# Weight ring tracked by half chunks: loads, arrival semaphores and release counts at half-slot granularity

A Trainium2 kernel in raw Bass, reviewed for correctness before it was run.

## The reference

~~~python
import math
import jax, jax.numpy as jnp
from jax import lax
import numpy as np
D_MODEL = 1024
BATCH = 1
SEQ = 256
DEPTH = 1
HEAD_DIM = 64
N_HEADS_MOBA = D_MODEL // HEAD_DIM // 2
N_HEADS_SWA = D_MODEL // HEAD_DIM // 2
N_KV_SWA = 2
N_HEADS = N_HEADS_MOBA + N_HEADS_SWA
D_MOBA = N_HEADS_MOBA * HEAD_DIM
D_SWA_Q = N_HEADS_SWA * HEAD_DIM
D_SWA_KV = N_KV_SWA * HEAD_DIM
D_MIX = D_MOBA + D_SWA_Q
D_IN = 3 * D_MOBA + D_SWA_Q + 2 * D_SWA_KV
MOBA_BLOCK = 256
MOBA_TOPK = 3
MOBA_QCHUNK = 32
SWA_WINDOW = 128
SWA_BLOCK = 128
REL_BUCKETS = 32
REL_MAX_DIST = 1024
N_EXPERTS = 32
TOP_K = 4
D_FF = 1024
SWIGLU_LIMIT = 7.0
SWIGLU_ALPHA = 1.702
EPS = 1e-5
NEG = -1e30
kernel_name = "hymba_moba_swa_sink_moe_adaln"
def rmsnorm(x, g):
    xf = x.astype(jnp.float32)
    y = xf * lax.rsqrt(jnp.mean(xf * xf, axis=-1, keepdims=True) + EPS)
    return (y * g.astype(jnp.float32)).astype(x.dtype)
def rel_bucket(dist):
    max_exact = REL_BUCKETS // 2
    n = jnp.maximum(dist, 0)
    nf = jnp.maximum(n, 1).astype(jnp.float32)
    large = max_exact + (jnp.log(nf / max_exact) / math.log(REL_MAX_DIST / max_exact)
                         * (REL_BUCKETS - max_exact)).astype(jnp.int32)
    large = jnp.minimum(large, REL_BUCKETS - 1)
    return jnp.where(n < max_exact, n, large)
def moba_attention(q, k, v, rel_table):
    B, S, H, Dh = q.shape
    L = MOBA_BLOCK
    Sp = -(-S // L) * L
    pad = Sp - S
    if pad:
        q, k, v = [jnp.pad(a, ((0, 0), (0, pad), (0, 0), (0, 0))) for a in (q, k, v)]
    nb = Sp // L
    kbh = k.reshape(B, nb, L, H, Dh).transpose(0, 3, 1, 2, 4)
    vbh = v.reshape(B, nb, L, H, Dh).transpose(0, 3, 1, 2, 4)
    kmean = jnp.mean(kbh.astype(jnp.float32), axis=3)
    gate = jnp.einsum('bshd,bhnd->bhsn', q.astype(jnp.float32), kmean)
    qblk = jnp.arange(Sp) // L
    past = jnp.arange(nb)[None, :] < qblk[:, None]
    gate = jnp.where(past, gate, NEG)
    kk = min(MOBA_TOPK, nb)
    _, sel = lax.top_k(gate, kk)
    QC = MOBA_QCHUNK
    nc = Sp // QC
    q_all = q.reshape(B, nc, QC, H, Dh).transpose(1, 0, 2, 3, 4)
    sel_all = sel.reshape(B, H, nc, QC, kk).transpose(2, 0, 1, 3, 4)
    table_h = rel_table.T
    b_ix = jnp.arange(B)[:, None, None, None]
    h_ix = jnp.arange(H)[None, :, None, None]
    offs = jnp.arange(L)
    scale = Dh ** -0.5
    def chunk(args):
        qc, selc, ci = args
        start = ci * QC
        qpos = start + jnp.arange(QC)
        own = start // L
        kg = kbh[b_ix, h_ix, selc]
        vg = vbh[b_ix, h_ix, selc]
        s_past = jnp.einsum('bqhd,bhqjld->bhqjl', qc, kg,
                            preferred_element_type=jnp.float32) * scale
        kpos = selc[..., None] * L + offs
        s_past = s_past + table_h[h_ix[..., None], rel_bucket(qpos[:, None, None] - kpos)].astype(jnp.float32)
        valid = jnp.arange(kk) < own
        s_past = jnp.where(valid[:, None], s_past, NEG)
        kown = lax.dynamic_index_in_dim(kbh, own, axis=2, keepdims=False)
        vown = lax.dynamic_index_in_dim(vbh, own, axis=2, keepdims=False)
        s_own = jnp.einsum('bqhd,bhld->bhql', qc, kown,
                           preferred_element_type=jnp.float32) * scale
        dist_own = qpos[:, None] - (own * L + offs)[None, :]
        s_own = jnp.where(dist_own >= 0,
                          s_own + table_h[:, rel_bucket(dist_own)][None].astype(jnp.float32), NEG)
        logits = jnp.concatenate([s_past.reshape(B, H, QC, kk * L), s_own], axis=-1)
        p = jax.nn.softmax(logits, axis=-1)
        p_past = p[..., :kk * L].reshape(B, H, QC, kk, L).astype(v.dtype)
        p_own = p[..., kk * L:].astype(v.dtype)
        return (jnp.einsum('bhqjl,bhqjld->bqhd', p_past, vg)
                + jnp.einsum('bhql,bhld->bqhd', p_own, vown))
    out = lax.map(chunk, (q_all, sel_all, jnp.arange(nc)))
    return out.transpose(1, 0, 2, 3, 4).reshape(B, Sp, H, Dh)[:, :S]
def swa_attention(q, k, v, sinks, rel_table):
    B, S, Hq, Dh = q.shape
    Hkv = k.shape[2]
    G = Hq // Hkv
    W = SWA_BLOCK
    nq = S // W
    qb = q.reshape(B, nq, W, Hkv, G, Dh)
    def band(a):
        prev = jnp.pad(a, ((0, 0), (W, 0), (0, 0), (0, 0)))[:, :S]
        return jnp.concatenate([prev.reshape(B, nq, W, Hkv, Dh),
                                a.reshape(B, nq, W, Hkv, Dh)], axis=2)
    kw, vw = band(k), band(v)
    s = jnp.einsum('bnqhgd,bnkhd->bnhgqk', qb, kw,
                   preferred_element_type=jnp.float32) * Dh ** -0.5
    qi = jnp.arange(W)
    ki = jnp.arange(2 * W)
    dist = qi[:, None] + W - ki[None, :]
    kpos = jnp.arange(nq)[:, None] * W - W + ki[None, :]
    allowed = (dist >= 0) & (dist < SWA_WINDOW) & (kpos[:, None, :] >= 0)
    bias = rel_table[rel_bucket(dist)].astype(jnp.float32).transpose(2, 0, 1).reshape(Hkv, G, W, 2 * W)
    s = jnp.where(allowed[None, :, None, None], s + bias, NEG)
    sink = jnp.broadcast_to(sinks.astype(jnp.float32).reshape(Hkv, G, 1, 1), s.shape[:-1] + (1,))
    p = jax.nn.softmax(jnp.concatenate([s, sink], axis=-1), axis=-1)[..., :-1].astype(v.dtype)
    o = jnp.einsum('bnhgqk,bnkhd->bnqhgd', p, vw)
    return o.reshape(B, S, Hq, Dh)
def moe_ffn(h, w_router, b_router, w_gate_up, b_gate_up, w_down, b_down):
    B, S, D = h.shape
    t = h.reshape(B * S, D)
    logits = (t @ w_router + b_router).astype(jnp.float32)
    top_val, top_idx = lax.top_k(logits, TOP_K)
    top_w = jax.nn.softmax(top_val, axis=-1)
    combine = jnp.sum(jax.nn.one_hot(top_idx, N_EXPERTS, dtype=jnp.float32) * top_w[..., None], axis=1)
    out = jnp.zeros((B * S, D), jnp.float32)
    for e in range(N_EXPERTS):
        gu = t @ w_gate_up[e] + b_gate_up[e]
        g = jnp.minimum(gu[:, :D_FF], SWIGLU_LIMIT)
        u = jnp.clip(gu[:, D_FF:], -SWIGLU_LIMIT, SWIGLU_LIMIT)
        y = ((u + 1) * (g * jax.nn.sigmoid(SWIGLU_ALPHA * g))) @ w_down[e] + b_down[e]
        out = out + combine[:, e:e + 1] * y
    return out.astype(h.dtype).reshape(B, S, D)
def setup_inputs(seed: int = 0) -> dict:
    key = jax.random.key(seed)
    ks = jax.random.split(key, 20)
    f32 = jnp.float32
    def nrm(k, shape, s):
        return jax.random.normal(k, shape, f32) * s
    return {
        "x": nrm(ks[0], (BATCH, SEQ, D_MODEL), 1.0),
        "c": nrm(ks[1], (BATCH, D_MODEL), 1.0),
        "g_attn": 1.0 + nrm(ks[2], (DEPTH, D_MODEL), 0.02),
        "w_ada": nrm(ks[3], (DEPTH, D_MODEL, 6 * D_MODEL), 0.5 * D_MODEL ** -0.5),
        "b_ada": nrm(ks[4], (DEPTH, 6 * D_MODEL), 0.02),
        "w_in": nrm(ks[5], (DEPTH, D_MODEL, D_IN), D_MODEL ** -0.5),
        "b_in": nrm(ks[6], (DEPTH, D_IN), 0.02),
        "w_out": nrm(ks[7], (DEPTH, D_MIX, D_MODEL), D_MIX ** -0.5),
        "b_out": nrm(ks[8], (DEPTH, D_MODEL), 0.02),
        "rel_table": nrm(ks[9], (REL_BUCKETS, N_HEADS), 0.5),
        "sinks": nrm(ks[10], (DEPTH, N_HEADS_SWA), 1.0),
        "g_ffn": 1.0 + nrm(ks[11], (DEPTH, D_MODEL), 0.02),
        "w_router": nrm(ks[12], (DEPTH, D_MODEL, N_EXPERTS), D_MODEL ** -0.5),
        "b_router": nrm(ks[13], (DEPTH, N_EXPERTS), 0.01),
        "w_gate_up": nrm(ks[14], (DEPTH, N_EXPERTS, D_MODEL, 2 * D_FF), D_MODEL ** -0.5),
        "b_gate_up": nrm(ks[15], (DEPTH, N_EXPERTS, 2 * D_FF), 0.02),
        "w_down": nrm(ks[16], (DEPTH, N_EXPERTS, D_FF, D_MODEL), D_FF ** -0.5),
        "b_down": nrm(ks[17], (DEPTH, N_EXPERTS, D_MODEL), 0.02),
        "g_final": 1.0 + nrm(ks[18], (D_MODEL,), 0.02),
    }
def reference(x, c, g_attn, w_ada, b_ada, w_in, b_in, w_out, b_out, rel_table, sinks,
              g_ffn, w_router, b_router, w_gate_up, b_gate_up, w_down, b_down, g_final):
    B, S, D = x.shape
    sc = jax.nn.silu(c)
    for l in range(DEPTH):
        mod = sc @ w_ada[l] + b_ada[l]
        shift_a, scale_a, gate_a, shift_f, scale_f, gate_f = [m[:, None, :] for m in jnp.split(mod, 6, axis=-1)]
        h = rmsnorm(x, g_attn[l]) * (1 + scale_a) + shift_a
        proj = h @ w_in[l] + b_in[l]
        i0 = D_MOBA
        i1 = 2 * D_MOBA
        i2 = 3 * D_MOBA
        i3 = i2 + D_SWA_Q
        i4 = i3 + D_SWA_KV
        q_m = proj[..., :i0].reshape(B, S, N_HEADS_MOBA, HEAD_DIM)
        k_m = proj[..., i0:i1].reshape(B, S, N_HEADS_MOBA, HEAD_DIM)
        v_m = proj[..., i1:i2].reshape(B, S, N_HEADS_MOBA, HEAD_DIM)
        q_s = proj[..., i2:i3].reshape(B, S, N_HEADS_SWA, HEAD_DIM)
        k_s = proj[..., i3:i4].reshape(B, S, N_KV_SWA, HEAD_DIM)
        v_s = proj[..., i4:].reshape(B, S, N_KV_SWA, HEAD_DIM)
        o_m = moba_attention(q_m, k_m, v_m, rel_table[:, :N_HEADS_MOBA])
        o_s = swa_attention(q_s, k_s, v_s, sinks[l], rel_table[:, N_HEADS_MOBA:])
        o = jnp.concatenate([o_m.reshape(B, S, D_MOBA), o_s.reshape(B, S, D_SWA_Q)], axis=-1)
        x = x + gate_a * (o @ w_out[l] + b_out[l])
        h = rmsnorm(x, g_ffn[l]) * (1 + scale_f) + shift_f
        x = x + gate_f * moe_ffn(h, w_router[l], b_router[l], w_gate_up[l], b_gate_up[l],
                                 w_down[l], b_down[l])
    return rmsnorm(x, g_final)
_drawn_inputs = setup_inputs
def setup_inputs(seed=0):
    import zlib
    import numpy as np
    out = dict(_drawn_inputs(seed))
    spreads = {}
    factors = {'g_attn': 7.695,
     'b_in': 6.587,
     'b_out': 5.025,
     'sinks': 23.02,
     'g_ffn': 3.731,
     'b_router': 5.731,
     'b_gate_up': 8.0,
     'b_down': 42.863,
     'g_final': 8.498}
    for name, (base, spread) in spreads.items():
        noise = np.random.default_rng([zlib.crc32(name.encode()), seed]).standard_normal(out[name].shape)
        drawn = base * np.exp(spread * noise) if base else spread * noise
        out[name] = __import__('jax').numpy.asarray(drawn.astype(out[name].dtype))
    for name, factor in factors.items():
        out[name] = (out[name] * factor).astype(out[name].dtype)
    return out
~~~

## The kernel before

This version passed the check below.

Parts that the change does not touch are left out, as marked.

~~~python
from contextlib import ExitStack
import math
import concourse.bass as bass
from concourse import mybir
import numpy as np
P = 128
D = 1024
S = 256
TT = S // P
KT = D // P
DH = 64
NH = 16
NHM = 8
D_IN = 2304
NE = 32
TOPK = 4
FF = 1024
LIMIT = 7.0
ALPHA = 1.702
EPS = 1e-5
NEG = -1e30
BIG = 3.0e38
BUCKETS = 32
MAX_DIST = 1024
WINDOW = 128
SLOTS = 64
PB = 4
ROUNDS = S // SLOTS
RING = 8
CW = 512
EPB = 4
CPE = 6
ITERS = NE // EPB
HB = 4
QW = CW // 2
F32 = mybir.dt.float32
I32 = mybir.dt.int32
ALU = mybir.AluOpType
ACT = mybir.ActivationFunctionType
AX = mybir.AxisListType
SHIFT_A, SCALE_A, GATE_A, SHIFT_F, SCALE_F, GATE_F = range(6)
ADA = [("ada", part * D + half * CW) for part in (SCALE_A, SHIFT_A, GATE_A, SHIFT_F, SCALE_F, GATE_F) for half in (0, 1)]
GATE_CHUNKS = [i for i, (_, first) in enumerate(ADA) if first // D in (GATE_A, GATE_F)]
Q_M, K_M, V_M, Q_S, KV_S = [("in", CW * i) for i in range(5)]
HEAD_CHUNKS = ADA[0:4] + [Q_M, K_M, ADA[4], V_M, ADA[5], Q_S, ADA[6], KV_S,
                          ("out", 0), ADA[7], ADA[8], ("out", CW), ADA[9], ADA[10], ADA[11]]
POOL_ADA = 7, 8, 9, 11
PRE = len(HEAD_CHUNKS)
def bucket_table():
    hot = np.zeros((BUCKETS + 2, 384), np.float32)
    exact = BUCKETS // 2
    for m in range(384):
        d = 255 - m
        if d >= 0:
            if d < exact:
                b = d
            else:
                nf = np.float32(d) / np.float32(exact)
                b = exact + int(np.float32(np.log(nf)) / np.float32(math.log(MAX_DIST / exact)) * np.float32(BUCKETS - exact))
# ... lines 60 to 69 left out
def build(nc, x, vectors, w_ada, b_ada_row, w_in, b_in_row, w_out, b_out, rel_table,
          sinks, w_router, b_router, w_gate_up, b_gate_up, w_down, b_down, g_final, bucket_hot, masks,
          toeplitz, out):
    with ExitStack() as ctx:
        def sb(name, shape, dt=F32):
            return ctx.enter_context(nc.sbuf_tensor(name, shape, dt))
        def sem(name):
            return ctx.enter_context(nc.semaphore(name))
        bank = [ctx.enter_context(nc.psum_tensor(f"bank{i}", [P, 512], F32)) for i in range(8)]
# ... lines 79 to 88 left out
        VECS = 90
# ... lines 90 to 118 left out
        def piece(n):
            used[0] += n
            return late[:, used[0] - n:used[0]]
        xT_e = piece(2 * KT * 2 * SLOTS).rearrange("p (b k n) -> p b k n", b=2, k=KT)
        gate, sig, up, act = piece(512), piece(512), piece(512), piece(512)
# ... lines 124 to 131 left out
        route = piece(TT * 160).rearrange("p (t n) -> p t n", t=TT)
        combT = piece(S)[0:NE, :]
        assert used[0] <= 8704
        logit, left = route[:, :, 0:40], route[:, :, 40:76]
        top8, chosen, combine = route[:, :, 76:84], route[:, :, 84:116], route[:, :, 116:148]
        top_stat = route[:, :, 148:152]
        bdown_sb = gates[0:NE, 0, :]
        gfin = gates[:, 0, :]
        bgu = hT[:, :, :].rearrange("p k n -> p (k n)")
        chunk_in = [sem(f"chunk_in{i}") for i in range(RING)]
        chunk_used = sem("chunk_used")
        x_in, vec_in, same_in, hot_in = sem("x_in"), sem("vec_in"), sem("same_in"), sem("hot_in")
        line_out, bias_in, b_out_in = sem("line_out"), sem("bias_in"), sem("b_out_in")
        b_out_gated, b_out_added, pads = sem("b_out_gated"), sem("b_out_added"), sem("pads")
        gfin_in, result_out, wr_in = sem("gfin_in"), sem("result_out"), sem("wr_in")
        consts, line_ready, line_copied = sem("consts"), sem("line_ready"), sem("line_copied")
        dve = sem("dve")
        mod_f_ready, shift_taken = sem("mod_f_ready"), sem("shift_taken")
        pool_sum, pool_rows = sem("pool_sum"), sem("pool_rows")
        squares, first_half, roots = sem("squares"), sem("first_half"), sem("roots")
        sc_sig, sc_ready = sem("sc_sig"), sem("sc_ready")
        xn_ready, x_turned, hT_dve, hT_act = sem("xn_ready"), sem("x_turned"), sem("hT_dve"), sem("hT_act")
        mod_ready, ada_rows, ada_taken = sem("mod_ready"), sem("ada_rows"), sem("ada_taken")
        proj, proj_act, proj_dve = sem("proj"), sem("proj_act"), sem("proj_dve")
        scores, lows, exps, probs_ready = sem("scores"), sem("lows"), sem("exps"), sem("probs_ready")
        p_turned, pT_ready, o_ready, o_taken = sem("p_turned"), sem("pT_ready"), sem("o_ready"), sem("o_taken")
        mixed, x1_ready, xn1_ready, x1_turned = sem("mixed"), sem("x1_ready"), sem("xn1_ready"), sem("x1_turned")
        h2_dve, h2_act, logits_ready, top_ready = sem("h2_dve"), sem("h2_act"), sem("logits_ready"), sem("top_ready")
        top_exp, chosen_ready, places = sem("top_exp"), sem("chosen_ready"), sem("places")
# ... lines 161 to 163 left out
        picks, gathered, xT_ready = sem("picks"), sem("gathered"), sem("xT_ready")
        gate_cut, is_ready = sem("gate_cut"), sem("is_ready")
        sig_ready, act_ready = sem("sig_ready"), sem("act_ready")
        dve_e = sem("dve_e")
        act_turned, actT_ready, y_ready = sem("act_turned"), sem("actT_ready"), sem("y_ready")
        g_turned, gT_ready, scattered = sem("g_turned"), sem("gT_ready"), sem("scattered")
        moe_done, x2_ready, fin_ready = sem("moe_done"), sem("x2_ready"), sem("fin_ready")
        block = ctx.enter_context(nc.Block())
        G, U, T, Y = bank[4], bank[5], bank[6], bank[7]
        def wait_chunk(eng, n, it=None):
            landed = 16 * (n // RING + 1)
            eng.wait_ge(chunk_in[n % RING], landed if it is None else it * (16 * EPB * CPE // RING) + landed)
        def chunk_no(kind):
            return HEAD_CHUNKS.index(kind)
        JOB_CHUNK = [chunk_no(kind) for kind in (Q_M, K_M, V_M, Q_S, KV_S)]
        OUT_STEPS = {10: 0, 11: 1, 12: 2, 13: 3, 15: 4, 17: 5}
        job_bank = (bank[0], bank[1], bank[2], bank[3]) * 2 + (bank[6], bank[7])
        mixer_bank = (bank[5], bank[4]), (bank[0], bank[1])
        gate_bank = {4: bank[5], 5: bank[5], 10: bank[3], 11: bank[6]}
        turned = (bank[4], bank[6]), (bank[7], bank[5])
        X1_ORDER = ((0, 0), (0, 1), (1, 0), (1, 1))
        X2_ORDER = ((0, 0), (1, 0), (0, 1), (1, 1))
        def job_signal(job):
            return (chunk_used if job % 2 else proj), 1
        def wait_job(eng, job):
            if job % 2:
                eng.wait_ge(chunk_used, JOB_CHUNK[job // 2] + 1)
            else:
                eng.wait_ge(proj, job // 2 + 1)
        def wait_experts(eng, it, e, chunks):
            eng.wait_ge(chunk_used, it * (EPB * CPE) + (PRE + CPE * e + chunks))
        def all_rounds(eng, body):
            with eng.Fori(0, ITERS) as p:
                body(p, p)
            eng.wait_ge(routed, 1)
            busiest = eng.value_load(peak[0:1, 0:1], min_val=1, max_val=S)
            with eng.If(busiest > SLOTS):
                with eng.Fori(1, (busiest + (SLOTS - 1)) // SLOTS) as r:
                    with eng.Fori(0, ITERS) as p:
                        body(r * ITERS + p, p)
            return (busiest + (SLOTS - 1)) // SLOTS * ITERS
        def head_of(h):
            return h if h < NHM else NHM + (h - NHM) // 2 + 4 * (h % 2)
        @block.sync
        def _(sp):
            for t in range(TT):
                sp.dma_start(x_rows[:, t, :], x[t * P:(t + 1) * P, :]).then_inc(x_in, 16)
            sp.dma_start(col[:, 0:VECS], vectors).then_inc(vec_in, 16)
            source = {"ada": w_ada, "in": w_in, "out": w_out}
            for n, (kind, first) in enumerate(HEAD_CHUNKS):
                if n == 3:
                    sp.wait_ge(line_copied, 1)
                if (kind, first) == KV_S:
                    sp.wait_ge(line_out, 16)
                    sp.dma_start(bias[:, :, :], bass.AP(toeplitz.tensor, toeplitz.offset, [[1, P], [384, NH], [1, S]])
                                 ).then_inc(bias_in, 16)
                if n >= RING:
                    sp.wait_ge(chunk_used, n - RING + 1)
                w = min(CW, source[kind].shape[1] - first)
                sp.dma_start(ring[:, n % RING, :, 0:w],
                             source[kind][:, first:first + w].rearrange("(k p) n -> p k n", p=P)
                             ).then_inc(chunk_in[n % RING], 16)
            def load_experts(it, p):
                for e in range(EPB):
                    for j in range(CPE):
                        n = PRE + CPE * e + j
                        sp.wait_ge(chunk_used, it * (EPB * CPE) + (n - RING + 1))
                        if j < 4:
                            src = w_gate_up[bass.ds(p * EPB + e, 1), :, j * CW:(j + 1) * CW]
                        else:
                            src = w_down[bass.ds(p * EPB + e, 1), :, (j - 4) * CW:(j - 3) * CW]
                        sp.dma_start(ring[:, n % RING], src.rearrange("a (k p) n -> p (a k) n", p=P)
                                     ).then_inc(chunk_in[n % RING], 16)
            all_rounds(sp, load_experts)
            for t in range(TT):
                sp.wait_ge(fin_ready, t + 1)
                sp.dma_start(out[t * P:(t + 1) * P, :], xn_rows[:, t, :]).then_inc(result_out, 16)
            sp.wait_ge(result_out, 16 * TT)
        @block.gpsimd
        def _(pool):
            pool_steps = [0]
            def pool_ada_chunk(i):
                n = chunk_no(ADA[i])
                wait_chunk(pool, n)
                w = ring[:, n % RING]
                pool.tensor_tensor(w, w, sc_sb.unsqueeze(2).broadcast_to([P, KT, CW]), ALU.mult).then_inc(pool_sum, 1)
                for rows in (4, 2, 1):
                    pool_steps[0] += 1
                    pool.wait_ge(pool_sum, pool_steps[0])
                    pool.tensor_tensor(w[:, 0:rows], w[:, 0:rows], w[:, rows:2 * rows], ALU.add
                                       ).then_inc(pool_sum if rows > 1 else pool_rows, 1)
            pool.memset(eps, EPS).then_inc(consts, 1)
            pool.memset(ones[:, :], 1.0).then_inc(consts, 1)
            pool.wait_ge(consts, 2)
            pool.affine_select(out=ident[:, :], in_=ones[:, :], compare_op=ALU.is_equal, fill=0.0,
                               base=0, pattern=[[-1, P]], channel_multiplier=1).then_inc(consts, 1)
            pool.affine_select(out=earlier[:, :], in_=ones[:, :], compare_op=ALU.is_gt, fill=0.0,
                               base=0, pattern=[[1, P]], channel_multiplier=-1).then_inc(consts, 1)
            pool.iota(slot_no[:, :], pattern=[[1, SLOTS]], base=0, channel_multiplier=0,
                      allow_small_or_imprecise_dtypes=True).then_inc(consts, 1)
            pool.wait_ge(x_turned, 4)
            pool.dma_start(xn_rows[:, 0, :], b_out.partition_broadcast(P)).then_inc(b_out_in, 16)
# ... lines 266 to 286 left out
        def _(a):
# ... lines 288 to 309 left out
            for dst, src in ((sink_sb[:, :], sinks.partition_broadcast(P)),
                             (br_sb[:, :], b_router.partition_broadcast(P)),
                             (wr_sb[:, :, :], w_router.rearrange("(k p) n -> p k n", p=P))):
                a.dma_start(dst, src).then_inc(wr_in, 16)
            a.wait_ge(mod_ready, 1)
            for k in range(KT):
# ... lines 316 to 390 left out
            def experts(it, p):
                for e in range(EPB):
                    u, odd = divmod(e, 2)
                    a.wait_ge(gate_cut, it * EPB + (e + 1))
                    a.activation(sig, gate, ACT.Sigmoid, scale=ALPHA).then_inc(sig_ready, 1)
                    if not odd:
                        a.wait_ge(g_turned, it * 2 + (u + 1))
                        a.wait_ge(scattered, it * 2 + (u + 2))
                        a.activation(gT.rearrange("p t s n -> p (t s n)"), G[:, :], ACT.Copy).then_inc(gT_ready, 1)
                    a.wait_ge(act_turned, it * EPB + (e + 1))
                    a.activation(actT, T[:, :], ACT.Copy).then_inc(actT_ready, 1)
                    wait_experts(a, it, e, 6)
# ... lines 403 to 410 left out
        def _(v):
# ... lines 412 to 418 left out
            for t in range(TT):
                v.tensor_scalar(xn_rows[:, t, :], x_rows[:, t, :], stat[:, 6 + t:7 + t], None, ALU.mult
                                ).then_inc(xn_ready, 1)
            v.wait_ge(sc_sig, 1)
            v.tensor_tensor(sc_sb, c_sb, sc_sb, ALU.mult).then_inc(sc_ready, 1)
            v.tensor_scalar(nbq_sb[:, 0:4], bi_sb[:, 0:4], -DH ** -0.5, None, ALU.mult)
            v.tensor_scalar(nbq_sb[:, 4:8], bi_sb[:, 12:16], -DH ** -0.5, None, ALU.mult)
            def ada_chunk(i):
                n = chunk_no(ADA[i])
                wait_chunk(v, n)
                acc, w = ada_acc[i % 2], ring[:, n % RING]
                if i > 6:
                    v.wait_ge(p_turned, NH)
                elif i >= 2:
                    v.wait_ge(chunk_used, chunk_no(ADA[i - 2]) + 1)
                link(v.tensor_scalar(acc, w[:, 0, :], sc_sb[:, 0:1], None, ALU.mult))
                for k in range(1, KT - 1):
                    link(v.scalar_tensor_tensor(acc, w[:, k, :], sc_sb[:, k:k + 1], acc, ALU.mult, ALU.add))
                v.scalar_tensor_tensor(acc, w[:, KT - 1, :], sc_sb[:, KT - 1:KT], acc, ALU.mult, ALU.add
                                       ).then_inc(ada_rows, 1)
            v.wait_ge(sc_ready, 1)
            for i in range(4):
                ada_chunk(i)
            v.wait_ge(chunk_used, 4)
            link(v.tensor_tensor(mul_a, bank[4][:, 0:8], ba_sb[:, SCALE_A * KT:(SCALE_A + 1) * KT], ALU.add))
            v.tensor_tensor(add_a, bank[4][:, 8:16], ba_sb[:, SHIFT_A * KT:(SHIFT_A + 1) * KT], ALU.add)
            v.scalar_tensor_tensor(mul_a, mul_a, 1.0, ga_sb, ALU.add, ALU.mult).then_inc(mod_ready, 1)
            v.wait_ge(mod_ready, 1)
            for k in range(KT):
                if k % 4 == 0:
                    v.wait_ge(x_turned, 1 + k // 4)
                last = v.tensor_scalar(hT[:, k, 0:P], bank[k // 4][:, (k % 4) * P:(k % 4 + 1) * P],
                                       mul_a[:, k:k + 1], add_a[:, k:k + 1], ALU.mult, ALU.add)
                if k % 4 == 3:
                    last.then_inc(hT_dve, 1)
            def take_gate(i):
                v.wait_ge(chunk_used, chunk_no(ADA[i]) + 1)
                g = gates[:, i // 10, (i % 2) * CW:(i % 2 + 1) * CW]
                v.tensor_tensor(g, gate_bank[i][:, :], g, ALU.add).then_inc(ada_taken, 1)
            def take_v(job):
                wait_job(v, job)
                if job == 9:
                    for t in range(TT):
                        last = v.tensor_tensor(v_rows[:, t, 512:640], job_bank[job][:, t * P:(t + 1) * P],
                                               v_rows[:, t, 512:640], ALU.add)
                else:
                    last = v.tensor_tensor(v_rows[:, job - 4, 0:512], job_bank[job][:, :], v_rows[:, job - 4, 0:512],
                                           ALU.add)
                last.then_inc(proj_dve, 1)
            v.wait_ge(same_in, 16 * 6)
            ada_chunk(4)
            ada_chunk(5)
            take_gate(4)
            take_v(4)
            ada_chunk(6)
            take_v(5)
            take_gate(5)
            v.wait_ge(chunk_used, chunk_no(ADA[6]) + 1)
            v.tensor_tensor(add_f[:, 0:4], bank[4][:, 16:20], ba_sb[:, SHIFT_F * KT:SHIFT_F * KT + 4], ALU.add
                            ).then_inc(shift_taken, 1)
            def logits(h):
                v.wait_ge(scores, h + 1)
                if h >= PB:
                    v.wait_ge(p_turned, h - PB + 1)
                hh = head_of(h)
                for t, lo, hi, b0 in ((1, 0, 256, 0), (0, 256, 384, P)):
                    start = BIG if h < NHM else nsink_sb[:, hh - NHM:hh - NHM + 1]
                    last = v.tensor_tensor_reduce(prob[:, h % PB, lo:hi], bank[h % 2][:, lo:hi],
                                                  bias[:, hh, b0:b0 + hi - lo], 1.0, start, ALU.add, ALU.min,
                                                  lowest[:, h, t:t + 1])
                last.then_inc(lows, 1)
            def normalise(h):
# ... lines 491 to 493 left out
                link(v.reciprocal(rowsum[:, h, :], rowsum[:, h, :]))
                v.tensor_scalar(prob[:, h % PB, 0:256], prob[:, h % PB, 0:256], rowsum[:, h, 1:2], None, ALU.mult)
                v.tensor_scalar(prob[:, h % PB, 256:384], prob[:, h % PB, 256:384], rowsum[:, h, 0:1], None, ALU.mult
                                ).then_inc(probs_ready, 1)
            def take_o(blk):
# ... lines 499 to 502 left out
            v.wait_ge(wr_in, 16 * 3)
            link(v.tensor_scalar(nsink_sb[:, :], sink_sb[:, :], -1.0, None, ALU.mult))
            for h in range(NH + 4):
                if h < NH:
                    logits(h)
                if 1 <= h <= NH:
                    normalise(h - 1)
                if h >= 5 and h % 2 == 1:
                    take_o((h - 5) // 2)
                if h == 4:
                    take_v(9)
            v.wait_ge(b_out_added, TT)
            def residual(half, t):
                if t == 0:
                    v.wait_ge(mixed, half + 1)
                else:
                    v.wait_ge(chunk_used, chunk_no(("out", half * CW)) + 1)
                cols = slice(half * CW, (half + 1) * CW)
                link(v.tensor_tensor(xn_rows[:, t, cols], mixer_bank[half][t][:, :], gates[:, 0, cols], ALU.mult))
                v.tensor_tensor(x_rows[:, t, cols], x_rows[:, t, cols], xn_rows[:, t, cols], ALU.add
                                ).then_inc(x1_ready, 1)
            def normalise_rows(t):
                v.wait_ge(roots, 2 + t)
                link(v.reciprocal(stat[:, 12 + t:13 + t], stat[:, 10 + t:11 + t]))
                v.tensor_scalar(xn_rows[:, t, :], x_rows[:, t, :], stat[:, 12 + t:13 + t], None, ALU.mult
                                ).then_inc(xn1_ready, 1)
            residual(0, 0)
            residual(0, 1)
            ada_chunk(10)
            residual(1, 0)
            normalise_rows(0)
            residual(1, 1)
            v.wait_ge(chunk_used, chunk_no(ADA[9]) + 1)
            v.tensor_tensor(add_f[:, 4:8], bank[2][:, 20:24], ba_sb[:, SHIFT_F * KT + 4:(SHIFT_F + 1) * KT], ALU.add)
            link(v.tensor_tensor(mul_f, bank[2][:, 24:32], ba_sb[:, SCALE_F * KT:(SCALE_F + 1) * KT], ALU.add))
            v.scalar_tensor_tensor(mul_f, mul_f, 1.0, gf_sb, ALU.add, ALU.mult).then_inc(mod_f_ready, 1)
            normalise_rows(1)
            take_gate(10)
            v.wait_ge(mod_f_ready, 1)
            for t in range(TT):
                v.wait_ge(x1_turned, 2 * t + 1)
                for k in range(4):
# ... lines 545 to 548 left out
            for t in range(TT):
                v.wait_ge(logits_ready, t + 1)
                link(v.tensor_tensor(logit[:, t, 0:NE], bank[t][:, 0:NE], br_sb[:, :], ALU.add))
                link(v.max(top8[:, t, :], logit[:, t, 0:NE]))
                v.tensor_scalar(top_stat[:, t, 0:1], top8[:, t, 0:1], -1.0, None, ALU.mult).then_inc(top_ready, 1)
                link(v.memset(top8[:, t, TOPK:8], BIG))
                link(v.match_replace(left[:, t, :], top8[:, t, :], logit[:, t, 0:NE + 4], -BIG))
                v.tensor_tensor(chosen[:, t, :], left[:, t, 0:NE], logit[:, t, 0:NE], ALU.is_lt
                                ).then_inc(chosen_ready, 1)
            v.wait_ge(places, 1)
            first = slot_of[:, :, 0:NE]
            link(v.scalar_tensor_tensor(first, bank[2][:, 0:TT * NE].rearrange("p (t e) -> p t e", t=TT), 2.0 * S,
                                        chosen[:, :, :], ALU.add, ALU.mult))
            link(v.tensor_scalar(first, first, 2.0 * S, None, ALU.subtract))
            def pick_tokens(first):
                for t in range(TT):
                    for i in range(2):
                        last = v.tensor_scalar(pick[:, t, i * SLOTS:(i + 1) * SLOTS], slot_no[:, :],
                                               slot_of[:, t, bass.ds(first + i, 1)], None, ALU.is_equal)
                last.then_inc(picks, 1)
            def weigh_tokens(first):
                for t in range(TT):
                    for i, at in ((0, first), (1, first + 1), (2, first)):
# ... lines 572 to 585 left out
            def experts(it, p):
                for e in range(EPB):
# ... lines 588 to 594 left out
                    wait_experts(v, it, e, 2)
                    v.tensor_scalar(gate, G[:, :], LIMIT, None, ALU.min).then_inc(gate_cut, 1)
                    v.wait_ge(gate_cut, it * EPB + (e + 1))
                    v.wait_ge(sig_ready, it * EPB + (e + 1))
                    v.tensor_tensor(gate, gate, sig, ALU.mult).then_inc(dve_e, 1)
                    if odd:
# ... lines 601 to 640 left out
        def _(pe):
            pe.wait_ge(hot_in, 48)
            pe.matmul(bank[7][0:NH, 0:384], table_sb[:, :], hot_sb, start=True, stop=True).then_inc(line_ready, 1)
            pe.wait_ge(consts, 5)
            for t in range(TT):
# ... lines 646 to 655 left out
            def free_bank(job):
                if job >= 4:
                    before = job - 4
                    if before in (4, 5):
                        pe.wait_ge(proj_dve, before - 3)
                    else:
                        pe.wait_ge(proj_act, before + 1 if before < 4 else before - 1)
            def columns(n, blocks, job):
                for b0 in range(0, len(blocks), 2):
                    free_bank(job)
                    for j, w_of in enumerate(blocks[b0:b0 + 2]):
                        for k in range(KT):
                            if job == 0 and j == 0 and k == 4:
                                pe.wait_ge(hT_dve, 2)
                                pe.wait_ge(hT_act, 2)
# ... lines 671 to 673 left out
                    job += 1
                return job
            def ada_total(i):
                if i in POOL_ADA:
                    acc = ring[:, chunk_no(ADA[i]) % RING, 0]
                    pe.wait_ge(pool_rows, POOL_ADA.index(i) + 1)
                else:
                    acc = ada_acc[i % 2]
                    pe.wait_ge(ada_rows, i + 1 if i < 7 else 8)
                if i in GATE_CHUNKS:
                    if i == 5:
                        pe.wait_ge(ada_taken, 1)
                    pe.matmul(gate_bank[i][:, :], ones[:, :], acc, start=True, stop=True).then_inc(chunk_used, 1)
                else:
                    at = 4 * (i if i < 4 else i - 2)
                    for m in range(HB):
                        last = pe.matmul((bank[4] if i < 7 else bank[2])[:, at + m:at + m + 1], acc[:, m * P:(m + 1) * P],
                                         ones[:, 0:1], start=True, stop=True)
                    last.then_inc(chunk_used, 1)
            for i in range(4):
                ada_total(i)
            n = 4
            pe.wait_ge(hT_dve, 1)
            pe.wait_ge(hT_act, 1)
            for kind in HEAD_CHUNKS[n:chunk_no(KV_S)]:
                slot = ring[:, n % RING]
                if kind in ADA:
                    ada_total(ADA.index(kind))
                    n += 1
                    continue
                wait_chunk(pe, n)
                if kind in (Q_M, K_M, Q_S):
                    job = columns(n, [lambda k, m=m: slot[:, k, m * P:(m + 1) * P] for m in range(HB)], job)
                else:
                    for t in range(TT):
                        free_bank(job)
# ... lines 710 to 715 left out
            def score(h):
                if h >= 2:
                    pe.wait_ge(lows, h - 1)
                rows = slice(DH * (h % 2), DH * (h % 2) + DH)
                kb = h // 2 if h < NHM else 4
                pe.matmul(bank[h % 2][:, 0:256], qT[rows, h // 2, P:2 * P], kT[rows, kb, :], start=True, stop=True)
# ... lines 722 to 730 left out
            def values(blk):
# ... lines 732 to 737 left out
                for t in range(TT):
                    for half in range(2):
                        h = 2 * blk + half
                        v0 = h * DH if h < NHM else 512 + half * DH
                        last = pe.matmul(o[DH * half:DH * half + DH, t * P:S], v_rows[:, t, v0:v0 + DH],
                                         probT[:, half, 256 * t:256 + 128 * t], start=(t == 0), stop=(t == 1))
                        if t == 1:
                            last.then_inc(o_ready, 1)
            def kv_piece(i):
                n = chunk_no(KV_S)
                w = ring[:, n % RING]
                if i == 0:
                    wait_chunk(pe, n)
                if i < 2:
# ... lines 752 to 754 left out
                    if i == 1:
                        last.then_inc(*job_signal(8))
                else:
                    t = i - 2
                    for k in range(KT):
                        last = pe.matmul(job_bank[9][:, t * P:(t + 1) * P], hT[:, k, t * P:(t + 1) * P],
                                         w[:, k, P:2 * P], start=(k == 0), stop=(k == KT - 1))
                    if t == 1:
                        last.then_inc(*job_signal(9))
            def project(half, k, t):
                n = chunk_no(("out", half * CW))
                last = pe.matmul(mixer_bank[half][t][:, :], hT[:, k, t * P:(t + 1) * P], ring[:, n % RING, k, :],
                                 start=(k == 0), stop=(k == KT - 1))
                if k == KT - 1:
                    last.then_inc(mixed if t == 0 else chunk_used, 1)
            pe.wait_ge(proj_act, 4)
            pe.wait_ge(proj_dve, 2)
            for h in range(NH + 3):
                if h < NH:
                    score(h)
                if h == 2:
                    pe.wait_ge(proj_act, 6)
                if 2 <= h < NH + 2:
                    turn_p(h - 2)
                if h == 4:
                    pe.wait_ge(proj_act, 7)
                if h >= 4 and h % 2 == 0:
                    values((h - 4) // 2)
                if h < 4:
                    kv_piece(h)
                if h in OUT_STEPS:
                    k = OUT_STEPS[h]
                    if k == 0:
                        wait_chunk(pe, chunk_no(("out", 0)))
                        pe.wait_ge(ada_taken, 2)
                        pe.wait_ge(shift_taken, 1)
# ... lines 791 to 798 left out
            ada_total(8)
            wait_chunk(pe, chunk_no(("out", CW)))
            for t in range(TT):
                for k in range(KT):
# ... lines 803 to 827 left out
            pe.matmul(bank[3][:, 0:NE], ones[:, :], chosen[:, 0, :], start=True, stop=False)
            pe.matmul(bank[3][:, 0:NE], ones[:, :], chosen[:, 1, :], start=False, stop=True).then_inc(places, 1)
            total = [[bank[2 * t + half] for half in range(2)] for t in range(TT)]
            def half_columns(rows, first, half):
                return rows[:, first:first + 2 * CW].rearrange("p (c h n) -> p h c n", c=2, h=2)[:, half]
            def gather():
                for k in range(KT):
# ... lines 835 to 846 left out
                if not stop:
                    last.then_inc(scattered, 1)
            def products(e, it, g, to, second_half):
                odd = e % 2
                for half in range(2):
                    pe.matmul(to[half * SLOTS:(half + 1) * SLOTS, :], is_expert[:, e % 2, :],
                              half_columns(bgu, g * FF, half), start=True, stop=False)
                for c in range(2):
                    n = PRE + CPE * e + 2 * g + c
                    wait_chunk(pe, n, it)
                    for k in range(KT):
                        if c == 0 and k == 4 and second_half is not None:
                            pe.wait_ge(xT_ready, second_half)
                        for half in range(2):
                            last = pe.matmul(to[half * SLOTS:(half + 1) * SLOTS, c * QW:(c + 1) * QW],
                                             xT_e[:, e // 2 % 2, k, odd * SLOTS:(odd + 1) * SLOTS],
                                             ring[:, n % RING, k, half * QW:(half + 1) * QW],
                                             start=False, stop=(c == 1 and k == KT - 1))
                    last.then_inc(chunk_used, 1)
            def experts(it, p):
                for e in range(EPB):
                    u, odd = divmod(e, 2)
                    first = PRE + CPE * e
                    pe.wait_ge(is_ready, it * EPB + (e + 1))
                    half_of_xT = 2 * (it * 2 + u)
                    if not odd:
                        pe.wait_ge(xT_ready, half_of_xT + 1)
                    products(e, it, 0, G, None if odd else half_of_xT + 2)
                    pe.wait_ge(y_ready, it * EPB + (e + 1))
                    if not odd:
                        pe.wait_ge(gT_ready, it * 2 + (u + 1))
                        scatter(False)
                        pe.wait_ge(gate_cut, it * EPB + (e + 1))
                        for t in range(TT):
                            for s in range(2):
                                last = pe.transpose(G[:, (2 * t + s) * P:(2 * t + s + 1) * P],
                                                    put[:, t, s * SLOTS:s * SLOTS + P], ident[:, :])
                        last.then_inc(g_turned, 1)
                    else:
                        pe.wait_ge(gate_cut, it * EPB + (e + 1))
                        pe.wait_ge(picks, it * 2 + (u + 2))
                        gather()
                    products(e, it, 1, U, None)
                    pe.wait_ge(act_ready, it * EPB + (e + 1))
                    for j in range(4):
                        last = pe.transpose(T[:, j * P:(j + 1) * P], act[:, j * P:(j + 1) * P], ident[:, :])
                    last.then_inc(act_turned, 1)
                    pe.wait_ge(actT_ready, it * EPB + (e + 1))
                    if odd:
                        pe.wait_ge(xT_ready, half_of_xT + 4)
                    for c in range(2):
                        n = first + 4 + c
                        wait_chunk(pe, n, it)
                        for k in range(KT):
                            blk, part = 2 * (k // 4) + k % 2, k % 4 // 2
                            for half in range(2):
                                rows = half ^ odd
                                last = pe.matmul(Y[rows * SLOTS:(rows + 1) * SLOTS, c * QW:(c + 1) * QW],
                                                 actT[:, blk * P + part * SLOTS:blk * P + (part + 1) * SLOTS],
                                                 ring[:, n % RING, k, half * QW:(half + 1) * QW],
                                                 start=(k == 0), stop=(k == KT - 1))
                        last.then_inc(chunk_used, 1)
            pe.wait_ge(picks, 1)
            gather()
            pe.wait_ge(comb_ready, TT)
            for t in range(TT):
                last = pe.transpose(U[0:NE, t * P:(t + 1) * P], combine[:, t, :], ident[:, :])
            last.then_inc(comb_turned, 1)
            pe.wait_ge(combT_ready, 1)
            pe.wait_ge(bdown_in, 16)
            pe.wait_ge(routed, 1)
            for t in range(TT):
                for half in range(2):
                    last = pe.matmul(total[t][half][:, :], combT[:, t * P:(t + 1) * P],
                                     half_columns(bdown_sb, 0, half), start=True, stop=False)
            last.then_inc(scattered, 1)
            pe.wait_ge(bgu_in, 16)
            bodies = all_rounds(pe, experts)
            pe.wait_ge(y_ready, bodies * EPB + 1)
            pe.wait_ge(gT_ready, bodies * 2 + 1)
            scatter(True)
def kernel(x, c, g_attn, w_ada, b_ada, w_in, b_in, w_out, b_out, rel_table, sinks, g_ffn, w_router, b_router,
           w_gate_up, b_gate_up, w_down, b_down, g_final):
    import concourse.bacc as bacc
    from concourse.bass_utils import run_bass_kernel_spmd
    def columns(a, tiles):
        return np.ascontiguousarray(np.asarray(a).reshape(tiles, P).T)
    b_in_0 = np.asarray(b_in)[0]
    swa_q = b_in_0[1536:2048].reshape(2, 4, DH).transpose(1, 0, 2).reshape(-1)
# ... lines 936 to 956 left out
    args = {name: nc.dram_tensor(name, a.shape, mybir.dt.from_np(a.dtype), kind="ExternalInput").ap()
            for name, a in arrays.items()}
    toeplitz = nc.dram_tensor("bias_lines", [NH, 384], F32, kind="Internal").ap()
    out = nc.dram_tensor("out", [S, D], F32, kind="ExternalOutput").ap()
# ... lines 961 to 964 left out
~~~

## The change

Each 2 MiB weight chunk in the eight-slot ring is now loaded by two 1 MiB DMAs, one for row blocks 0 to 3 and one for row blocks 4 to 7, each with its own arrival semaphore. Consumers can start on the first half while the second is still in flight, and the expert products and the first output projection hand back each half as soon as it is read. A single counter, `half_used`, replaces `chunk_used` and advances by two per chunk, so every older wait is rescaled by two. The aim is less waiting on weight traffic with the arithmetic left as it was.

~~~diff
--- before.py
+++ after.py
@@ -26,8 +26,9 @@
 SLOTS = 64
 PB = 4
 ROUNDS = S // SLOTS
 RING = 8
+HT = KT // 2
 CW = 512
 EPB = 4
 CPE = 6
 ITERS = NE // EPB
@@ -137,10 +138,10 @@
         top_stat = route[:, :, 148:152]
         bdown_sb = gates[0:NE, 0, :]
         gfin = gates[:, 0, :]
         bgu = hT[:, :, :].rearrange("p k n -> p (k n)")
-        chunk_in = [sem(f"chunk_in{i}") for i in range(RING)]
-        chunk_used = sem("chunk_used")
+        half_in = [[sem(f"half_in{i}_{hf}") for hf in range(2)] for i in range(RING)]
+        half_used = sem("half_used")
         x_in, vec_in, same_in, hot_in = sem("x_in"), sem("vec_in"), sem("same_in"), sem("hot_in")
         line_out, bias_in, b_out_in = sem("line_out"), sem("bias_in"), sem("b_out_in")
         b_out_gated, b_out_added, pads = sem("b_out_gated"), sem("b_out_added"), sem("pads")
         gfin_in, result_out, wr_in = sem("gfin_in"), sem("result_out"), sem("wr_in")
@@ -169,11 +170,14 @@
         g_turned, gT_ready, scattered = sem("g_turned"), sem("gT_ready"), sem("scattered")
         moe_done, x2_ready, fin_ready = sem("moe_done"), sem("x2_ready"), sem("fin_ready")
         block = ctx.enter_context(nc.Block())
         G, U, T, Y = bank[4], bank[5], bank[6], bank[7]
-        def wait_chunk(eng, n, it=None):
+        def wait_half(eng, n, hf, it=None):
             landed = 16 * (n // RING + 1)
-            eng.wait_ge(chunk_in[n % RING], landed if it is None else it * (16 * EPB * CPE // RING) + landed)
+            eng.wait_ge(half_in[n % RING][hf], landed if it is None else it * (16 * EPB * CPE // RING) + landed)
+        def wait_chunk(eng, n):
+            for hf in range(2):
+                wait_half(eng, n, hf)
         def chunk_no(kind):
             return HEAD_CHUNKS.index(kind)
         JOB_CHUNK = [chunk_no(kind) for kind in (Q_M, K_M, V_M, Q_S, KV_S)]
         OUT_STEPS = {10: 0, 11: 1, 12: 2, 13: 3, 15: 4, 17: 5}
@@ -183,16 +187,16 @@
         turned = (bank[4], bank[6]), (bank[7], bank[5])
         X1_ORDER = ((0, 0), (0, 1), (1, 0), (1, 1))
         X2_ORDER = ((0, 0), (1, 0), (0, 1), (1, 1))
         def job_signal(job):
-            return (chunk_used if job % 2 else proj), 1
+            return (half_used, 2) if job % 2 else (proj, 1)
         def wait_job(eng, job):
             if job % 2:
-                eng.wait_ge(chunk_used, JOB_CHUNK[job // 2] + 1)
+                eng.wait_ge(half_used, 2 * (JOB_CHUNK[job // 2] + 1))
             else:
                 eng.wait_ge(proj, job // 2 + 1)
         def wait_experts(eng, it, e, chunks):
-            eng.wait_ge(chunk_used, it * (EPB * CPE) + (PRE + CPE * e + chunks))
+            eng.wait_ge(half_used, it * (2 * EPB * CPE) + 2 * (PRE + CPE * e + chunks))
         def all_rounds(eng, body):
             with eng.Fori(0, ITERS) as p:
                 body(p, p)
             eng.wait_ge(routed, 1)
@@ -216,25 +220,29 @@
                 if (kind, first) == KV_S:
                     sp.wait_ge(line_out, 16)
                     sp.dma_start(bias[:, :, :], bass.AP(toeplitz.tensor, toeplitz.offset, [[1, P], [384, NH], [1, S]])
                                  ).then_inc(bias_in, 16)
-                if n >= RING:
-                    sp.wait_ge(chunk_used, n - RING + 1)
                 w = min(CW, source[kind].shape[1] - first)
-                sp.dma_start(ring[:, n % RING, :, 0:w],
-                             source[kind][:, first:first + w].rearrange("(k p) n -> p k n", p=P)
-                             ).then_inc(chunk_in[n % RING], 16)
+                for hf in range(2):
+                    if n >= RING:
+                        sp.wait_ge(half_used, 2 * (n - RING) + hf + 1)
+                    sp.dma_start(ring[:, n % RING, hf * HT:(hf + 1) * HT, 0:w],
+                                 source[kind][hf * HT * P:(hf + 1) * HT * P, first:first + w].rearrange(
+                                     "(k p) n -> p k n", p=P)).then_inc(half_in[n % RING][hf], 16)
             def load_experts(it, p):
                 for e in range(EPB):
                     for j in range(CPE):
                         n = PRE + CPE * e + j
-                        sp.wait_ge(chunk_used, it * (EPB * CPE) + (n - RING + 1))
-                        if j < 4:
-                            src = w_gate_up[bass.ds(p * EPB + e, 1), :, j * CW:(j + 1) * CW]
-                        else:
-                            src = w_down[bass.ds(p * EPB + e, 1), :, (j - 4) * CW:(j - 3) * CW]
-                        sp.dma_start(ring[:, n % RING], src.rearrange("a (k p) n -> p (a k) n", p=P)
-                                     ).then_inc(chunk_in[n % RING], 16)
+                        for hf in range(2):
+                            sp.wait_ge(half_used, it * (2 * EPB * CPE) + (2 * (n - RING) + hf + 1))
+                            rows = slice(hf * HT * P, (hf + 1) * HT * P)
+                            if j < 4:
+                                src = w_gate_up[bass.ds(p * EPB + e, 1), rows, j * CW:(j + 1) * CW]
+                            else:
+                                src = w_down[bass.ds(p * EPB + e, 1), rows, (j - 4) * CW:(j - 3) * CW]
+                            sp.dma_start(ring[:, n % RING, hf * HT:(hf + 1) * HT],
+                                         src.rearrange("a (k p) n -> p (a k) n", p=P)
+                                         ).then_inc(half_in[n % RING][hf], 16)
             all_rounds(sp, load_experts)
             for t in range(TT):
                 sp.wait_ge(fin_ready, t + 1)
                 sp.dma_start(out[t * P:(t + 1) * P, :], xn_rows[:, t, :]).then_inc(result_out, 16)
@@ -424,23 +432,25 @@
             v.tensor_scalar(nbq_sb[:, 0:4], bi_sb[:, 0:4], -DH ** -0.5, None, ALU.mult)
             v.tensor_scalar(nbq_sb[:, 4:8], bi_sb[:, 12:16], -DH ** -0.5, None, ALU.mult)
             def ada_chunk(i):
                 n = chunk_no(ADA[i])
-                wait_chunk(v, n)
+                wait_half(v, n, 0)
                 acc, w = ada_acc[i % 2], ring[:, n % RING]
                 if i > 6:
                     v.wait_ge(p_turned, NH)
                 elif i >= 2:
-                    v.wait_ge(chunk_used, chunk_no(ADA[i - 2]) + 1)
+                    v.wait_ge(half_used, 2 * (chunk_no(ADA[i - 2]) + 1))
                 link(v.tensor_scalar(acc, w[:, 0, :], sc_sb[:, 0:1], None, ALU.mult))
                 for k in range(1, KT - 1):
+                    if k == HT:
+                        wait_half(v, n, 1)
                     link(v.scalar_tensor_tensor(acc, w[:, k, :], sc_sb[:, k:k + 1], acc, ALU.mult, ALU.add))
                 v.scalar_tensor_tensor(acc, w[:, KT - 1, :], sc_sb[:, KT - 1:KT], acc, ALU.mult, ALU.add
                                        ).then_inc(ada_rows, 1)
             v.wait_ge(sc_ready, 1)
             for i in range(4):
                 ada_chunk(i)
-            v.wait_ge(chunk_used, 4)
+            v.wait_ge(half_used, 8)
             link(v.tensor_tensor(mul_a, bank[4][:, 0:8], ba_sb[:, SCALE_A * KT:(SCALE_A + 1) * KT], ALU.add))
             v.tensor_tensor(add_a, bank[4][:, 8:16], ba_sb[:, SHIFT_A * KT:(SHIFT_A + 1) * KT], ALU.add)
             v.scalar_tensor_tensor(mul_a, mul_a, 1.0, ga_sb, ALU.add, ALU.mult).then_inc(mod_ready, 1)
             v.wait_ge(mod_ready, 1)
@@ -451,9 +461,9 @@
                                        mul_a[:, k:k + 1], add_a[:, k:k + 1], ALU.mult, ALU.add)
                 if k % 4 == 3:
                     last.then_inc(hT_dve, 1)
             def take_gate(i):
-                v.wait_ge(chunk_used, chunk_no(ADA[i]) + 1)
+                v.wait_ge(half_used, 2 * (chunk_no(ADA[i]) + 1))
                 g = gates[:, i // 10, (i % 2) * CW:(i % 2 + 1) * CW]
                 v.tensor_tensor(g, gate_bank[i][:, :], g, ALU.add).then_inc(ada_taken, 1)
             def take_v(job):
                 wait_job(v, job)
@@ -472,9 +482,9 @@
             take_v(4)
             ada_chunk(6)
             take_v(5)
             take_gate(5)
-            v.wait_ge(chunk_used, chunk_no(ADA[6]) + 1)
+            v.wait_ge(half_used, 2 * (chunk_no(ADA[6]) + 1))
             v.tensor_tensor(add_f[:, 0:4], bank[4][:, 16:20], ba_sb[:, SHIFT_F * KT:SHIFT_F * KT + 4], ALU.add
                             ).then_inc(shift_taken, 1)
             def logits(h):
                 v.wait_ge(scores, h + 1)
@@ -515,9 +525,9 @@
             def residual(half, t):
                 if t == 0:
                     v.wait_ge(mixed, half + 1)
                 else:
-                    v.wait_ge(chunk_used, chunk_no(("out", half * CW)) + 1)
+                    v.wait_ge(half_used, 2 * (chunk_no(("out", half * CW)) + 1))
                 cols = slice(half * CW, (half + 1) * CW)
                 link(v.tensor_tensor(xn_rows[:, t, cols], mixer_bank[half][t][:, :], gates[:, 0, cols], ALU.mult))
                 v.tensor_tensor(x_rows[:, t, cols], x_rows[:, t, cols], xn_rows[:, t, cols], ALU.add
                                 ).then_inc(x1_ready, 1)
@@ -531,9 +541,9 @@
             ada_chunk(10)
             residual(1, 0)
             normalise_rows(0)
             residual(1, 1)
-            v.wait_ge(chunk_used, chunk_no(ADA[9]) + 1)
+            v.wait_ge(half_used, 2 * (chunk_no(ADA[9]) + 1))
             v.tensor_tensor(add_f[:, 4:8], bank[2][:, 20:24], ba_sb[:, SHIFT_F * KT + 4:(SHIFT_F + 1) * KT], ALU.add)
             link(v.tensor_tensor(mul_f, bank[2][:, 24:32], ba_sb[:, SCALE_F * KT:(SCALE_F + 1) * KT], ALU.add))
             v.scalar_tensor_tensor(mul_f, mul_f, 1.0, gf_sb, ALU.add, ALU.mult).then_inc(mod_f_ready, 1)
             normalise_rows(1)
@@ -682,15 +692,15 @@
                     pe.wait_ge(ada_rows, i + 1 if i < 7 else 8)
                 if i in GATE_CHUNKS:
                     if i == 5:
                         pe.wait_ge(ada_taken, 1)
-                    pe.matmul(gate_bank[i][:, :], ones[:, :], acc, start=True, stop=True).then_inc(chunk_used, 1)
+                    pe.matmul(gate_bank[i][:, :], ones[:, :], acc, start=True, stop=True).then_inc(half_used, 2)
                 else:
                     at = 4 * (i if i < 4 else i - 2)
                     for m in range(HB):
                         last = pe.matmul((bank[4] if i < 7 else bank[2])[:, at + m:at + m + 1], acc[:, m * P:(m + 1) * P],
                                          ones[:, 0:1], start=True, stop=True)
-                    last.then_inc(chunk_used, 1)
+                    last.then_inc(half_used, 2)
             for i in range(4):
                 ada_total(i)
             n = 4
             pe.wait_ge(hT_dve, 1)
@@ -764,10 +774,14 @@
             def project(half, k, t):
                 n = chunk_no(("out", half * CW))
                 last = pe.matmul(mixer_bank[half][t][:, :], hT[:, k, t * P:(t + 1) * P], ring[:, n % RING, k, :],
                                  start=(k == 0), stop=(k == KT - 1))
-                if k == KT - 1:
-                    last.then_inc(mixed if t == 0 else chunk_used, 1)
+                if t == 0 and k == KT - 1:
+                    last.then_inc(mixed, 1)
+                elif t == 1 and half == 0 and k in (HT - 1, KT - 1):
+                    last.then_inc(half_used, 1)
+                elif t == 1 and k == KT - 1:
+                    last.then_inc(half_used, 2)
             pe.wait_ge(proj_act, 4)
             pe.wait_ge(proj_dve, 2)
             for h in range(NH + 3):
                 if h < NH:
@@ -852,18 +866,20 @@
                     pe.matmul(to[half * SLOTS:(half + 1) * SLOTS, :], is_expert[:, e % 2, :],
                               half_columns(bgu, g * FF, half), start=True, stop=False)
                 for c in range(2):
                     n = PRE + CPE * e + 2 * g + c
-                    wait_chunk(pe, n, it)
                     for k in range(KT):
+                        if k % HT == 0:
+                            wait_half(pe, n, k // HT, it)
                         if c == 0 and k == 4 and second_half is not None:
                             pe.wait_ge(xT_ready, second_half)
                         for half in range(2):
                             last = pe.matmul(to[half * SLOTS:(half + 1) * SLOTS, c * QW:(c + 1) * QW],
                                              xT_e[:, e // 2 % 2, k, odd * SLOTS:(odd + 1) * SLOTS],
                                              ring[:, n % RING, k, half * QW:(half + 1) * QW],
                                              start=False, stop=(c == 1 and k == KT - 1))
-                    last.then_inc(chunk_used, 1)
+                        if k % HT == HT - 1:
+                            last.then_inc(half_used, 1)
             def experts(it, p):
                 for e in range(EPB):
                     u, odd = divmod(e, 2)
                     first = PRE + CPE * e
@@ -895,18 +911,20 @@
                     if odd:
                         pe.wait_ge(xT_ready, half_of_xT + 4)
                     for c in range(2):
                         n = first + 4 + c
-                        wait_chunk(pe, n, it)
                         for k in range(KT):
+                            if k % HT == 0:
+                                wait_half(pe, n, k // HT, it)
                             blk, part = 2 * (k // 4) + k % 2, k % 4 // 2
                             for half in range(2):
                                 rows = half ^ odd
                                 last = pe.matmul(Y[rows * SLOTS:(rows + 1) * SLOTS, c * QW:(c + 1) * QW],
                                                  actT[:, blk * P + part * SLOTS:blk * P + (part + 1) * SLOTS],
                                                  ring[:, n % RING, k, half * QW:(half + 1) * QW],
                                                  start=(k == 0), stop=(k == KT - 1))
-                        last.then_inc(chunk_used, 1)
+                            if k % HT == HT - 1:
+                                last.then_inc(half_used, 1)
             pe.wait_ge(picks, 1)
             gather()
             pe.wait_ge(comb_ready, TT)
             for t in range(TT):
~~~

## The check

The check is the build for the chip, then a run in the instruction-level simulator with its race detector on. The run must end, and the outputs must be finite and agree with the reference within bounds. The ways it can end:

A. it passes
B. a data race: two accesses to the same memory (SBUF, PSUM or DRAM) that nothing orders, a PSUM bank conflict among them
C. a semaphore race: a wait that different increments can meet, or an increment or clear that is not ordered with a wait and can change what the wait sees
D. deadlock or hang: instructions wait on each other for ever, whether the build finds the cycle, the simulator stops, or the run times out
E. NaN or inf turns up in an output or on the way
F. wrong values: finite, but they differ from the reference by more than the check allows
G. a read of memory that was never written or still holds another tile's data, or an access out of bounds
H. the build refuses the kernel: no space, an operand or instruction that the hardware rules do not allow, or a check of the builder such as low-precision accumulation
I. the chip stops the program with an error

## The review, before the run

**Release counter.** Every chunk must add exactly 2 to `half_used`, in chunk order and from one engine.
- All visible increments come from PE: `ada_total` (+2 in both branches), odd jobs through `(half_used, 2)`, `project`, `products` and the down-projection loop.
- Chunks 0–3 give 8, which matches `v.wait_ge(half_used, 8)`. Chunks 4–10 bring it to 22, and KV_S (11) to 24 at `kv_piece(3)`.
- `out` 0 (12) adds 1 at k=3 and 1 at k=7, giving 26, which matches `residual(0, 1)`.
- ADA7 and ADA8 give 30, and `out` CW adds 2 for 32, which matches `residual(1, 1)`. ADA9–11 end at 38 = 2·PRE.
- Each expert adds 6·2 = 12, so a trip adds 48. `wait_experts` and `load_experts` both use `it * (2 * EPB * CPE)` = 48·it.

**Slot reuse.** The load of chunk n, half hf, waits for `2 * (n - RING) + hf + 1`.
- Where the count jumps by two, both halves are released together, as before.
- For chunk 12, the load of chunk 20 half 0 waits for 25. That value arrives at `project(0, 3, 1)`, after blocks 0–3 have been read.
- Expert chunks signal after both `half` matmuls of k=3 and of k=7. The DMA then writes blocks disjoint from those still being read.
- Pool's in-place reduction takes both halves through `wait_chunk`, and PE signals only after `pool_rows`.

**Arrival semaphores.** Each (slot, half) pair has its own semaphore, with at most one DMA in flight.
- The next load into a half follows PE's `half_used`, which follows the consumer's wait on `half_in`. This is the one-semaphore-per-slot discipline that the Trainium skill's "DMA: Bandwidth & Descriptors" asks for.
- A trip has 24 chunks over 8 slots, so 3 loads per half add 48. The wait adds `16 * EPB * CPE // RING` = 48 per trip. As 24 is divisible by 8, the slot for each n is fixed.

**Readers.** `ada_chunk` waits for half 0, then for half 1 at `k == HT`. That k=4 lies inside `range(1, KT - 1)`, so blocks 4–7 are all covered. Expert loops wait at k=0 and k=4. Head projections wait for both halves.

**Deadlock.** SP issues half 0 then half 1, and each waits on a value no later than the old chunk wait. PE consumes in the same order. The new wait at k=4 depends only on a chunk eight places earlier, so no cycle is added.

**Layout.** Source rows `hf * HT * P` onward, rearranged `(k p)`, land in blocks `hf * HT` onward, the mapping of the old single DMA. The expert slice `[ds, rows, cols]` with `p (a k) n` gives [128, 4, 512] on both sides. KV_S keeps w = 256.

**Resources.** Eight more semaphores bring the total to roughly 100 of the 256 on the core, of which some are reserved. Counter values stay under about 1600 even with four rounds. SBUF and PSUM allocation do not change, nor does any accumulation group or its order, so numerics are unchanged.

**Least trust.** The early release in `project`, at `k in (HT - 1, KT - 1)` for half 0, rests on omitted code running both t at each k, with t=1 last.
- The k==0 step waits for `ada_taken` 2 and `shift_taken` 1 before either bank is used, which fits projecting both t per step.
- The old kernel treated t=1, k=7 as the last read. ADA7 must already have followed it, or the old counts would have been wrong.
- The `out` CW chunk keeps a single release at its end.

**Second doubt.** Compute increments of 2 are new. The skill's overview page lists compute semaphores as stepping by 1, so a builder refusal is possible. However, `then_inc` takes an explicit amount, and no shown text states that a step of 2 is rejected. A leftover `chunk_used` in omitted lines would also stop the build. All visible uses are converted, and no visible caller still passes `it` to `wait_chunk`.

Chances: A 0.82, B 0.04, C 0.03, D 0.03, E 0.01, F 0.01, G 0.01, H 0.04, I 0.01.

Forecast: A

## The result

The version passed the check.

## Why

The change stands on one invariant. Every chunk must add exactly 2 to `half_used`, in chunk order, from one engine. The printed increments keep it.

**Head counts.** `HEAD_CHUNKS` holds 19 chunks.
- `ada_total` adds 2 in both branches. Odd jobs add 2 through `return (half_used, 2) if job % 2 else (proj, 1)`.
- `project` adds 1 + 1 for output half 0, and 2 for output half 1.
- The head therefore ends at 38 = 2·PRE, which is the base in `2 * (PRE + CPE * e + chunks)`.

Had one branch kept an increment of 1, each chunk that passes through it would leave the count one short, and every later threshold would lie above its event. The waits would be met late or never.

**Expert counts.** Each chunk adds 1 after k=3 and 1 after k=7 (`if k % HT == HT - 1`), placed after the inner `for half` loop. Six chunks add 12, and a trip of four experts adds 48. This equals `it * (2 * EPB * CPE)` in both `wait_experts` and `load_experts`. An increment inside the `half` loop would have doubled the rate and let SP overwrite blocks still to be read.

**Half release.** Chunk n, half hf is loaded after `2 * (n - RING) + hf + 1`.
- For n = 20 the values are 25 and 26. Chunk 12, output half 0, produces them at `k in (HT - 1, KT - 1)` with t=1.
- At 25, blocks 0 to 3 must have been read for both t. All visible increments come from PE, and PE's matmuls complete in program order. The value is therefore safe if t=0 reads those blocks before t=1 reads block 3.
- The calls that set this order are left out above. The pass, with the race detector on, supports the order but does not print it.

Where the count jumps by 2, both halves are released only at the end of the chunk, as before.

**Arrival.** `half_in[n % RING][hf]` has one load outstanding at a time, because the next load needs `half_used`, which follows the reader's own wait.
- Slot 3 shows the arithmetic. Chunks 3, 11 and 19 bring each half to 48, and `16 * (19 // 8 + 1)` is 48.
- The trip then adds chunks 27 and 35, giving 80. Chunk 19 of the next trip gives 96 = 48 + 48.
- The term `16 * EPB * CPE // RING` rightly stays unscaled, since each half has its own semaphore. One semaphore per slot for both halves would have received 32 per chunk, and a count of 16 would not say which half had landed. The Trainium skill's "DMA: Bandwidth & Descriptors" warns against two DMAs in flight sharing a semaphore.

**Readers.** `products` and the down-projection wait at k=0 and k=4, before the first matmul on each half. `ada_chunk` waits for half 1 at `k == HT`, which its loop reaches. Pool's in-place product covers all eight blocks at once and still goes through `wait_chunk`, which waits for both halves.

**Progress.** The second half waits for 2(n−RING)+2, the old threshold rescaled, and the first half for one less. No load waits for a later event than before.

**Layout.** Rows from `hf * HT * P` land in blocks from `hf * HT`, so each block holds the same weights, and the matmul order is unchanged.

The pass also shows that the build accepts a compute increment of 2. No timing is shown, so any gain is not run. Nothing above shows whether the inputs used made `busiest > SLOTS`, so the extra rounds may not have been exercised.

## On a chip

No chip run is shown. The Trainium skill's "Trainium Kernel Development and Optimization" states that compute semaphores increment by 1, while this code uses `.then_inc(half_used, 2)`; the simulator pass shows that the build and the simulator take the step of 2, and its behaviour on a chip is not run. Whether smaller DMAs with earlier starts save time on a chip also rests on nothing shown.

## The review in hindsight

The forecast was right. The deciding step was "Every chunk must add exactly 2 to `half_used`, in chunk order and from one engine", followed by actual counts: 8, 22, 24, 26, 30, 32, 38, then 48 per trip. Those numbers bear on the semaphore, deadlock and early-overwrite suspicions together, because every wait the change rescales is a threshold on that sequence; the order of the reads before each partial increment has to be checked as well.

The review also worked the one new threshold that is met partway through a head chunk, 25 for chunk 20, and named `project` as the place of least trust. That was fair, since the order of t and k there lies in lines left out above. Its argument from the old version settles less than it may seem. The old single release at t=1, k=7 constrains only the end of the chunk, not the order of reads around k=3. The passing run supports that order.

The doubt about compute steps of 2 was raised from the skill's rule and correctly weighed as a small build risk. The build accepted it.

## What to carry to other kernels

When a buffer's release is split into parts on one shared counter, write out the running total over the prologue and over one loop trip, and check every rescaled wait against it. Check that each partial increment comes after the last reader of that part, across all inner loops and both passes over the data. Give each part its own arrival semaphore. If each part is still filled by one DMA per chunk, the per-trip arrival term keeps its old size, while the release term scales with the number of parts.
